# A change to a kernel

A Trainium2 kernel in Tile. Each change is traced through the code before it is run; then its result is given, and at the end why.

## The inputs

From the reference program:

~~~python
D_MODEL = 1024
BATCH = 1
SEQ = 256
DEPTH = 2
GRID_W = 64
CTX_LEN = 256
NORM_EPS = 1e-6
ROPE_THETA = 10000.0
Q_BLOCK = 128
GDN_HEADS = 8
GDN_DK = 64
GDN_DV = 64
GDN_CONV = 5
GDN_CHUNK = 64
GDN_QK_W = GDN_HEADS * GDN_DK
GDN_V_W = GDN_HEADS * GDN_DV
MLA_HEADS = 8
MLA_NOPE = 64
MLA_ROPE = 32
MLA_V = 64
MLA_Q_LORA = 256
MLA_KV_LORA = 128
NA_HEADS = 8
NA_DIM = 64
NA_WIN_H = 8
NA_WIN_W = 16
NA_W = NA_HEADS * NA_DIM
GQA_HEADS = 8
GQA_KV_HEADS = 2
GQA_DIM = 64
D_FF = -(-(8 * D_MODEL) // (3 * 256)) * 256
EVEN_SPLITS = (2 * GDN_QK_W + GDN_V_W, GDN_V_W, 2 * GDN_HEADS, 2 * GDN_HEADS, MLA_Q_LORA, MLA_KV_LORA, MLA_ROPE)
ODD_SPLITS = (NA_W, NA_W, NA_W, GQA_HEADS * GQA_DIM, GQA_KV_HEADS * GQA_DIM, GQA_KV_HEADS * GQA_DIM)
IN_EVEN = sum(EVEN_SPLITS)
IN_ODD = sum(ODD_SPLITS)
MIX_EVEN = GDN_V_W + MLA_HEADS * MLA_V
MIX_ODD = NA_W + GQA_HEADS * GQA_DIM
N_EVEN = (DEPTH + 1) // 2
N_ODD = DEPTH // 2
HEAD_DIM = 64
ATTN_WIDTH = D_MODEL // 2
KV_HEADS = 2
def setup_inputs(seed=0):
    out = dict(first_inputs(seed))
    for name, value in second_inputs(seed + 1).items():
        if name != "x":
            out[name + "_2"] = value
    return out
def setup_inputs(seed=0):
    import zlib
    import numpy as np
    out = dict(_drawn_inputs(seed))
    spreads = {}
    factors = {'mla_q_norm': 4.703,
     'mla_kv_norm': 2.98,
     'na_rpb': 12.351,
     'gqa_q_norm': 4.458,
     'gqa_k_norm': 4.477,
     'conv_ln_b_2': 4.665,
     'gdn_out_norm': 2.921}
    for name, (base, spread) in spreads.items():
        noise = np.random.default_rng([zlib.crc32(name.encode()), seed]).standard_normal(out[name].shape)
        drawn = base * np.exp(spread * noise) if base else spread * noise
        out[name] = jnp.asarray(drawn.astype(out[name].dtype))
    for name, factor in factors.items():
        out[name] = (out[name] * factor).astype(out[name].dtype)
    return out
~~~

## The kernel

This version passes the check below. Parts that the changes do not touch are left out, as marked.

~~~python
import math
from contextlib import ExitStack
import numpy as np
import concourse.bass as bass
import concourse.tile as tile
from concourse import mybir
from concourse._compat import with_exitstack
F32 = mybir.dt.float32
FR = mybir.dt.float32r
BF = mybir.dt.bfloat16
I32 = mybir.dt.int32
AF = mybir.ActivationFunctionType
ALU = mybir.AluOpType
AX = mybir.AxisListType
PSUM = bass.MemoryType.PSUM
DRAM = bass.MemoryType.DRAM
D = 1024
S = 256
EPS = 1e-6
NEG = -1.0e30
def _consts():
    packs = {}
    def put(pack, name, a):
        a = np.asarray(a, np.float32).reshape(128, -1)
        packs.setdefault(pack, []).append((name, a))
# ... lines 26 to 43 left out
    def axial(rot):
        t = np.arange(S)
        n = rot // 4
        inv = (10000.0 ** (-(np.arange(n, dtype=np.float32)) / np.float32(n))).astype(np.float32)
        row = (t // 64).astype(np.float32)
        col = (t % 64).astype(np.float32)
        ang = np.concatenate([row[:, None] * inv, col[:, None] * inv], -1).astype(np.float32)
        cs, sn = np.cos(ang.astype(np.float64)), np.sin(ang.astype(np.float64))
        full = np.concatenate([cs, cs, -sn, sn], -1)
        return full.reshape(2, 128, 2 * rot).transpose(1, 0, 2)
# ... lines 54 to 79 left out
CONST, COFF = _consts()
class Ctx:
    pass
def load_const(K, pack, pool):
    t = sbt(K, [128, CONST[pack].shape[1]], F32, "const_" + pack, 1, pool)
    K.nc.gpsimd.dma_start(t, K.ins["const_" + pack])
    K.cst[pack] = t
def const(K, n):
    pack, a, b = COFF[n]
    return K.cst[pack][:, a:b]
def setup(K, tc, ctx, ins, out):
    K.nc = tc.nc
    K.tc = tc
    K.ins = ins
    K.out = out
    K.n = 0
    K.sb = ctx.enter_context(tc.tile_pool(name="sb", bufs=1))
    K.cur = K.sb
    K.dr = ctx.enter_context(tc.tile_pool(name="dr", bufs=1, space=DRAM))
    K.cst = {}
    K.open = []
    K.np = 2
    K.c = lambda n: const(K, n)
def nm(K, s="t"):
    K.n += 1
    return f"{s}{K.n}"
def sbt(K, shape, dt=F32, tag=None, bufs=1, pool=None):
    return (pool or K.sb).tile(shape, dt, name=nm(K, tag or "u"), tag=tag or nm(K, "one"), bufs=bufs)
def cut(K, shape, dt=F32, tag=None, bufs=1):
    return sbt(K, shape, dt, tag, bufs, K.cur)
class Pool:
    def __init__(self, K, name, side="left"):
        self.K, self.name, self.side = K, name, side
    def __enter__(self):
        K = self.K
        self.cm = K.tc.tile_pool(name=nm(K, self.name), bufs=1, reuse_waits="tile", side=self.side)
        p = self.cm.__enter__()
        self.old = K.cur
        K.cur = p
        return p
    def __exit__(self, *a):
        self.K.cur = self.old
        return self.cm.__exit__(*a)
def opened(K, name, side="left"):
    cm = K.tc.tile_pool(name=nm(K, name), bufs=1, reuse_waits="tile", side=side)
    p = cm.__enter__()
    K.open.append((p, cm))
    return p
def closed(K, p):
    for q, cm in K.open:
        if q is p:
            cm.__exit__(None, None, None)
class On:
    def __init__(self, K, pool):
        self.K, self.pool = K, pool
    def __enter__(self):
        self.old, self.K.cur = self.K.cur, self.pool
    def __exit__(self, *a):
        self.K.cur = self.old
class Banks:
    def __init__(self, K, kinds, alias=()):
        self.K, self.kinds, self.alias = K, kinds, dict(alias)
    def __enter__(self):
        K = self.K
        self.cm = K.tc.tile_pool(name=nm(K, "ps"), bufs=1, space=PSUM, reuse_waits="tile")
        K.ps = self.cm.__enter__()
        K.kinds, K.alias = self.kinds, self.alias
    def __exit__(self, *a):
        return self.cm.__exit__(*a)
def bank(K, kind):
    kind = K.alias.get(kind, kind)
    return K.ps.tile([128, 512], F32, name=nm(K, kind), tag=kind, bufs=K.kinds[kind])
def acc(K):
    return bank(K, "acc")
def aux(K):
    return bank(K, "aux")
KG = 2
class Weights:
    def __init__(self, K, pool, rb, hb, tag=""):
        self.K, self.tag = K, tag
        self.raws, self.parts, self.nr = [], [], 0
        self.pool = pool
        self.add(pool, rb, hb)
    def add(self, pool, rb, hb):
        self.raws.append((pool, rb))
        self.parts.append((pool, hb))
        self.order()
    def drop(self):
        self.raws.pop()
        self.parts.pop()
        self.order()
    def order(self):
        def spread(xs):
            at = [((i + 0.5) / n, j) for j, (_, n) in enumerate(xs) for i in range(n)]
            return [xs[j] for _, j in sorted(at)]
        self.ro, self.po = spread(self.raws), spread(self.parts)
    def tiles(self):
        K = self.K
        rp, rn = self.ro[self.nr % len(self.ro)]
        pp, pn = self.po[self.nr % len(self.po)]
        self.nr += 1
        return (sbt(K, [128, KG, 512], F32, "wraw", rn, rp), sbt(K, [128, KG, 512], FR, "whi" + self.tag, pn, pp),
                sbt(K, [128, KG, 512], FR, "wlo" + self.tag, pn, pp))
    def cut(self, raw, hi, lo, eng):
        self.K.nc.scalar.copy(hi, raw)
        (eng or self.K.nc.vector).tensor_tensor(lo, raw, hi.bitcast(F32), op=ALU.subtract)
    def load(self, w, kt0, nk, c0, wd, eng=None):
        raw, hi, lo = self.tiles()
        self.K.nc.sync.dma_start(raw[:, :nk, :wd],
                                 w[kt0 * 128:(kt0 + nk) * 128, c0:c0 + wd].rearrange("(k p) n -> p k n", p=128))
        self.cut(raw[:, :nk, :wd], hi[:, :nk, :wd], lo[:, :nk, :wd], eng)
        return hi, lo
    def load2(self, wa, wb, kt0, c0):
        raw, hi, lo = self.tiles()
        for i, w in enumerate((wa, wb)):
            self.K.nc.sync.dma_start(raw[:, :, i * 256:(i + 1) * 256],
                                     w[kt0 * 128:(kt0 + KG) * 128, c0:c0 + 256].rearrange("(k p) n -> p k n", p=128))
        self.cut(raw, hi, lo, None)
        return hi, lo
def split(K, hi, lo, src, hi_eng=None):
    nc = K.nc
    (hi_eng or nc.scalar.copy)(hi, src)
    nc.vector.tensor_tensor(lo, src, hi.bitcast(F32), op=ALU.subtract)
def newton(K, v, post=1.0, tag=""):
# ... lines 204 to 216 left out
    return y
def rsqrt(K, ss, scale, eps, post=1.0, tag=""):
    p, n = ss.shape[0], ss.shape[-1]
    v = sbt(K, [128, 1 if n == 1 else 64], F32, "rsv%d" % (n == 1) + tag, 2)[:, :n][:p]
    K.nc.vector.tensor_scalar(v, ss, float(scale), float(eps), op0=ALU.mult, op1=ALU.add)
    return newton(K, v, post, tag)
def rstd2(K, ss, tag=""):
    v = sbt(K, [128, 1], F32, "rsv1" + tag, 2)
    K.nc.vector.tensor_scalar(v, ss[:, 0:1], ss[:, 1:2], D * EPS, op0=ALU.add, op1=ALU.add)
    return newton(K, v, math.sqrt(D), tag)
def mod_begin(K):
# ... lines 228 to 230 left out
    e = sbt(K, [128, 8, 2])
    nc.scalar.activation(e, cc, AF.Tanh, scale=0.5)
    s = sbt(K, [128, 8, 2])
    nc.vector.scalar_tensor_tensor(s, e, 1.0, cc, op0=ALU.add, op1=ALU.mult)
# ... lines 235 to 240 left out
    K.grow = [[K.dr.tile([2, D], F32, name=f"grow{l}{i}") for i in range(2)] for l in range(2)]
    K.modc = [sbt(K, [128, 2, 48]) for l in range(2)]
def mod_chunk(K, W, pool, l, n, both=False):
    nc = K.nc
    ps = bank(K, "gv")
    row = sbt(K, [5, 512], F32, "mrow", 1, pool)
    nc.gpsimd.dma_start(row[4:5, :], K.ins["b_mod"][l, n * 512:(n + 1) * 512].unsqueeze(0))
    for g in range(0, 8, KG):
        hi, lo = W.load(K.ins["w_mod"][l], g, KG, n * 512, 512, nc.gpsimd if both and g % 4 else None)
        for k in range(KG):
            kt = g + k
            nc.tensor.matmul(ps[:4, :], K.cl[:, kt, :], hi[:, k, :], start=(kt == 0), stop=False)
            nc.tensor.matmul(ps[:4, :], K.cl[:, kt, :], lo[:, k, :], start=False, stop=(kt == 7))
    nc.scalar.copy(row[:4, :], ps[:4, :])
    sec, half = divmod(n, 2)
    sel = K.c("sel")[:5, :]
    ps = bank(K, "gv")
    if sec in (2, 5):
        i = sec // 3
# ... lines 260 to 268 left out
    dst = K.modc[l][:, :, f0:f0 + 4]
    src = ps[:, :8].rearrange("p (f s) -> p s f", s=2)
    if sec in (1, 4):
        gain = K.col("pre")[:, (l * 2 + sec // 3) * 8 + half * 4:(l * 2 + sec // 3) * 8 + half * 4 + 4]
        nc.vector.scalar_tensor_tensor(dst, src, 1.0, bc(gain, [128, 2, 4], 1), op0=ALU.add, op1=ALU.mult)
    else:
        nc.vector.tensor_copy(dst, src)
def gate_row(K, l, s, i):
    t = cut(K, [128, D])
    K.nc.gpsimd.dma_start(t, K.grow[l][i][s].partition_broadcast(128))
    return t
def coef_mod(K, l, i, s):
    m = K.modc[l]
    sh, sc = 24 * i, 24 * i + 8
    return lambda k: (m[:, s, sc + k:sc + k + 1], m[:, s, sh + k:sh + k + 1])
def rstd_of(K, h, junk, scale=1.0 / D, eps=EPS):
    nc = K.nc
    ss = sbt(K, [128, 1], F32, "ss", 8)
    nc.scalar.activation(junk, h, AF.Square, accum_out=ss)
    return rsqrt(K, ss, scale, eps)
def to_features(K, x, coef, hi, lo, t):
    nc = K.nc
    tk = slice(t * 128, (t + 1) * 128)
    for k4 in range(0, 8, 4):
        ps = aux(K)
        for k in range(4):
            nc.tensor.transpose(ps[:, k * 128:(k + 1) * 128], x[:, (k4 + k) * 128:(k4 + k + 1) * 128], K.ident)
        src = ps.rearrange("p (k t) -> p k t", k=4)
        if coef is not None:
            u = cut(K, [128, 4, 128], F32, "u32", 2)
            for k in range(4):
                a, b = coef(k4 + k)
                nc.scalar.activation(u[:, k, :], ps[:, k * 128:(k + 1) * 128], AF.Identity, scale=a, bias=b)
            src = u
        split(K, hi[:, k4:k4 + 4, tk], lo[:, k4:k4 + 4, tk], src)
def norm_tile(K, h, ss, coef, hi, lo, t, row=None):
    r = rstd2(K, ss, "n")
    x = cut(K, [128, D], F32, "xn", 2)
    for q in range(2):
        cs = slice(q * 512, q * 512 + 512)
        if row is not None:
            K.nc.vector.scalar_tensor_tensor(x[:, cs], h[:, cs], r, row[:, cs], op0=ALU.mult, op1=ALU.mult)
        else:
            K.nc.vector.tensor_scalar_mul(x[:, cs], h[:, cs], r)
    to_features(K, x, coef, hi, lo, t)
def squares(K, h, ss, q, tag="sqj"):
    j = cut(K, [128, 512], F32, tag, 1)
    K.nc.scalar.activation(j, h[:, q * 512:q * 512 + 512], AF.Square, accum_out=ss[:, q:q + 1])
def post_norm(K, G, hdst, after, sq=True, T=2):
    nc = K.nc
    ys, sss = {}, {}
    def consume(c, t, ps):
        if t not in ys:
            ys[t] = cut(K, [128, D], F32, "y", T)
            sss[t] = cut(K, [128, 2], F32, "yss", 4)
        y, ss = ys[t], sss[t]
        cs = slice(c * 512, c * 512 + 512)
        junk = cut(K, [128, 512], F32, "yj", 1)
        nc.scalar.activation(junk, ps, AF.Square, accum_out=ss[:, c:c + 1])
        nc.vector.tensor_tensor(y[:, cs], ps, G(t)[:, cs], op=ALU.mult)
        if c == 1:
            r = rstd2(K, ss, "p")
            s2 = cut(K, [128, 2], F32, "hss", 4)
            h = hdst(t)
            for q in range(2):
                cq = slice(q * 512, q * 512 + 512)
                nc.vector.scalar_tensor_tensor(h[:, cq], y[:, cq], r, h[:, cq], op0=ALU.mult, op1=ALU.add)
                if sq:
                    squares(K, h, s2, q)
            after(t, s2)
    return consume
def mm3(K, ps, ah, al, bh, bl, start, stop):
    mm = K.nc.tensor.matmul
    mm(ps, ah, bh, start=start, stop=False)
    mm(ps, ah, bl, start=False, stop=False)
    mm(ps, al, bh, start=False, stop=stop)
def kts(xh, xl, n=None):
    return [(xh[:, k, :], xl[:, k, :]) for k in range(n or xh.shape[1])]
def by_chunk(nc_, T):
    return [(c, t) for c in range(nc_) for t in range(T)]
def linear_tok(K, W, xs, w, chunks, order, consume, kord=None):
    KT = len(xs)
    kord = kord or list(range(KT))
    ws = {}
    for ci, t in order:
        c0, wd = chunks[ci]
        if ci not in ws:
            gs = sorted({kt // KG for kt in kord}, key=lambda g: min(kord.index(k) for k in range(g * KG, min(KT, g * KG + KG))))
            ws[ci] = {g: W.load(w, g * KG, min(KG, KT - g * KG), c0, wd) for g in gs}
        ps = acc(K)
        tk = slice(t * 128, (t + 1) * 128)
        for i, kt in enumerate(kord):
            wh, wl = ws[ci][kt // KG]
            mm3(K, ps[:, :wd], xs[kt][0][:, tk], xs[kt][1][:, tk], wh[:, kt % KG, :wd], wl[:, kt % KG, :wd],
                i == 0, i == KT - 1)
        consume(ci, t, ps)
def linear_feat(K, W, xh, xl, w, KT, c0, fts, T, consume):
    for i0 in range(0, len(fts), 4):
        nf = min(4, len(fts) - i0)
        f0 = fts[i0]
        ws = [W.load(w, g, min(KG, KT - g), c0 + f0 * 128, nf * 128) for g in range(0, KT, KG)]
        for f in range(nf):
            ps = acc(K)
            fs = slice(f * 128, (f + 1) * 128)
            for kt in range(KT):
                wh, wl = ws[kt // KG]
                mm3(K, ps[:, :T], wh[:, kt % KG, fs], wl[:, kt % KG, fs], xh[:, kt, :T], xl[:, kt, :T],
                    kt == 0, kt == KT - 1)
            consume(f0 + f, ps)
def linear_deep(K, W, src, w, KT, lags, consume):
    G = range(0, KT, KG)
    for c in range(2):
        pss = {t: acc(K) for t in range(len(lags))}
        held = {}
        lag = lags if c else [0] * len(lags)
        for i in range(len(G) + max(lag)):
            if i < len(G):
                nk = min(KG, KT - G[i])
                held[i] = W.load(w, G[i], nk, c * 512, 512) + src(G[i], nk)
            for t in range(len(lags)):
                j = i - lag[t]
                if not 0 <= j < len(G):
                    continue
                wh, wl, xh, xl = held[j]
                tk = slice(t * 128, (t + 1) * 128)
                nk = min(KG, KT - G[j])
                for k in range(nk):
                    mm3(K, pss[t], xh[:, k, tk], xl[:, k, tk], wh[:, k, :], wl[:, k, :],
                        G[j] + k == 0, G[j] + k == KT - 1)
                if j == len(G) - 1:
                    consume(c, t, pss[t])
def feat_split(K, hi, lo, ps, scale=1.0):
    if scale == 1.0:
        return split(K, hi, lo, ps)
    K.nc.scalar.mul(hi, ps, float(scale))
    K.nc.vector.scalar_tensor_tensor(lo, ps, float(scale), hi.bitcast(F32), op0=ALU.mult, op1=ALU.subtract)
def heads_T(K, src, hi, lo, T, scale=1.0):
    ps = aux(K)
    for t in range(T):
        K.nc.tensor.transpose(ps[:, t * 128:(t + 1) * 128], src(t), K.ident)
    feat_split(K, hi, lo, ps[:, :T * 128], scale)
def attend(K, pair, t, score, v, O, scale=1.0):
    nc = K.nc
    sm = cut(K, [128, 2], F32, "sm", 4)
    pts = []
    for hh in range(2):
        h = 2 * pair + hh
        ps, nmx = score(h, t, bank(K, "s"))
        n = ps.shape[-1]
        if nmx is None:
            nmx = cut(K, [128, 1], F32, "nmx", 6)
            nc.vector.tensor_reduce(nmx, ps, axis=AX.X, op=ALU.max, negate=True)
        if scale != 1.0:
            nc.vector.tensor_scalar_mul(nmx, nmx, float(scale))
        p = cut(K, [128, 512], F32, "p", K.np)
        nc.scalar.activation(p[:, :n], ps, AF.Exp, bias=nmx, scale=float(scale), accum_out=sm[:, hh:hh + 1])
        tp = bank(K, "tp")
        for j in range(n // 128):
            nc.tensor.transpose(tp[:, j * 128:(j + 1) * 128], p[:, j * 128:(j + 1) * 128], K.ident)
        pt = cut(K, [128, 512], F32, "pt", K.np)
        if hh:
            nc.vector.tensor_copy(pt[:, :n], tp[:, :n])
        else:
            nc.scalar.copy(pt[:, :n], tp[:, :n])
        pts.append((pt, n // 128))
    po = bank(K, "po")
    for hh in range(2):
        pt, nj = pts[hh]
# ... lines 437 to 441 left out
    nc.vector.tensor_tensor(O.rearrange("p (h d) -> p h d", h=2), po[:, :128].rearrange("p (h d) -> p h d", h=2),
                            bc(r, [128, 2, 64], 2), op=ALU.mult)
def out_features(K, O, hi, lo, k0, t):
    n = O.shape[-1] // 128
    ps = aux(K)
    for k in range(n):
        K.nc.tensor.transpose(ps[:, k * 128:(k + 1) * 128], O[:, k * 128:(k + 1) * 128], K.ident)
    tk = slice(t * 128, (t + 1) * 128)
    split(K, hi[:, k0:k0 + n, tk], lo[:, k0:k0 + n, tk], ps[:, :n * 128].rearrange("p (k t) -> p k t", k=n))
def bc(ap, shape, axis):
    return ap.unsqueeze(axis).to_broadcast(shape)
def l0_inproj_small(K, W):
    ws = [W.load(K.ins["w_in_even"], g, KG, 2048, 448) for g in range(0, 8, KG)]
    pss = [bank(K, k) for k in ("g", "g", "g", "po")]
    for kt in range(8):
        wh, wl = ws[kt // KG]
        for t in range(4):
            tk = slice(t * 128, (t + 1) * 128)
            mm3(K, pss[t][:, :448], K.uh[:, kt, tk], K.ul[:, kt, tk], wh[:, kt % KG, :448], wl[:, kt % KG, :448],
                kt == 0, kt == 7)
    for t in range(4):
        K.nc.scalar.copy(K.small[:, t, :], pss[t][:, :448])
def l0_first_norm(K, mods):
    nc = K.nc
    X = cut(K, [128, 4, D], F32)
# ... lines 467 to 475 left out
    for k in range(8):
        ps = acc(K)
        xk = X[:, :, k * 128:(k + 1) * 128]
        for t in range(4):
            nc.tensor.transpose(ps[:, t * 128:(t + 1) * 128], xk[:, t, :], K.ident)
        ps = ps.rearrange("p (t c) -> p t c", t=4)
# ... lines 482 to 493 left out
def l0_mla(K, O):
    nc = K.nc
    sm = K.small
    qh, ql = cut(K, [128, 2, 512], FR), cut(K, [128, 2, 512], FR)
    ch, cl = cut(K, [128, 512], FR), cut(K, [128, 512], FR)
    kh = [cut(K, [128, 512], FR) for _ in range(2)]
# ... lines 500 to 521 left out
    for k in range(4):
        ps = acc(K)
        for t in range(4):
            nc.tensor.transpose(ps[:, t * 128:(t + 1) * 128], ns[t][:, k * 128:(k + 1) * 128], K.ident)
# ... lines 526 to 530 left out
        g = K.col("mla_qn")[:, k:k + 1] if k < 2 else K.col("mla_kvn")
        h, l = (qh[:, k, :], ql[:, k, :]) if k < 2 else (ch, cl)
        nc.scalar.mul(h, ps, g)
        nc.vector.scalar_tensor_tensor(l, ps, g, h.bitcast(F32), op0=ALU.mult, op1=ALU.subtract)
    WK, WQ = Weights(K, K.cur, 1, 1, "k"), Weights(K, K.cur, 1, 1, "q")
    wkh, wkl = WK.load(K.ins["w_kv"], 0, 2, 0, 512)
    for t in range(4):
        ps = acc(K)
        tk = slice(t * 128, (t + 1) * 128)
        mm3(K, ps, ch[:, tk], cl[:, tk], wkh[:, 1, :], wkl[:, 1, :], True, True)
        nc.scalar.copy(vt[:, t, :], ps)
    scale = 96.0 ** -0.5
    wq = None
    for pair in range(4):
# ... lines 545 to 563 left out
        for t in range(4):
            n = 256 if t < 2 else 512
            def score(h, t, ps):
                q1, q2, k1, k2 = heads[h]
                tk = slice(t * 128, (t + 1) * 128)
                mm3(K, ps[:, :n], q1[:, tk], q2[:, tk], k1[:, :n], k2[:, :n], True, True)
                return ps[:, :n], None
            attend(K, pair, t, score, lambda h, j: vt[:, j, h * 64:(h + 1) * 64],
                   O[:, t, pair * 128:(pair + 1) * 128], scale)
def gdn_conv(K, W, f0, nf, silu):
    nc = K.nc
    cw = K.col("conv").rearrange("p (c j) -> p c j", j=5)
    def consume(f, ps):
        x = K.xcs[f % 2]
        nc.scalar.copy(x[:, :, 2:258], ps.rearrange("p (s t) -> p s t", s=2))
        o = cut(K, [128, 2, 256], F32, "cvo", 2)
        nc.vector.tensor_scalar_mul(o, x[:, :, 0:256], cw[:, f, 0:1])
        for j in range(1, 5):
            nc.vector.scalar_tensor_tensor(o, x[:, :, j:j + 256], cw[:, f, j:j + 1], o, op0=ALU.mult, op1=ALU.add)
        s = cut(K, [128, 512], F32, "cvs", 2)
        of = o.rearrange("p s t -> p (s t)")
        if silu:
            nc.scalar.activation(s, of, AF.Silu)
        else:
            nc.scalar.activation(s, of, AF.Tanh, scale=0.5)
            nc.vector.scalar_tensor_tensor(s, s, 1.0, of, op0=ALU.add, op1=ALU.mult)
        tp = bank(K, "tp")
        for t in range(4):
            nc.tensor.transpose(tp[:, t * 128:(t + 1) * 128], s[:, t * 128:(t + 1) * 128], K.ident)
        dst = K.qkv[f // 4][:, :, (f % 4) * 128:(f % 4 + 1) * 128]
        nc.scalar.mul(dst, tp.rearrange("p (t c) -> p t c", t=4), 1.0 if silu else 0.5)
    linear_feat(K, W, K.uh, K.ul, K.ins["w_in_even"], 8, 0, list(range(f0, f0 + nf)), 512, consume)
def gdn_gate(K, W):
    nc = K.nc
    def consume(ci, t, ps):
        g = cut(K, [128, 512], F32, "cvs", 2)
        e = cut(K, [128, 8, 64], F32, "cvo", 2)
        ef = e.rearrange("p h v -> p (h v)")
        nc.scalar.mul(g, ps, 0.5)
        nc.scalar.activation(ef, g, AF.Tanh)
        nc.vector.scalar_tensor_tensor(ef, ef, 1.0, g, op0=ALU.add, op1=ALU.mult)
        nc.gpsimd.tensor_tensor(e, e, bc(K.row("out_norm"), [128, 8, 64], 1), op=ALU.mult)
        nc.gpsimd.dma_start(K.gated[t], ef)
    linear_tok(K, W, kts(K.uh, K.ul), K.ins["w_in_even"], [(1536, 512)], [(0, t) for t in range(4)], consume)
# ... lines 608 to 631 left out
    nc.scalar.activation(e, ab, AF.Exp, scale=-1.0)
# ... lines 633 to 649 left out
    K.g, K.beta = g, beta
    K.eg, K.ekd, K.glc = [], [], []
    for d, sx in enumerate("fb"):
        gd = g[:, :, d * 8:(d + 1) * 8]
        ps = aux(K)
# ... lines 655 to 671 left out
def gdn_matrices(K):
    nc = K.nc
    for t in (1, 0, 3, 2):
# ... lines 675 to 694 left out
        for d, sx in enumerate("fb"):
            R = cut(K, [128, 8, 64], F32, "gR", 2)
# ... lines 697 to 702 left out
            E = cut(K, [128, 8, 64], F32, "gE", 2)
            nc.scalar.activation(E, ps.rearrange("p (h c) -> p h c", h=8), AF.Exp)
            nc.gpsimd.tensor_tensor(E, E, bc(K.beta[:, t, dh], [128, 8, 64], 2), op=ALU.mult)
            Q = cut(K, [128, 8, 64], F32, "gQ", 2)
# ... lines 707 to 711 left out
def gdn_invert(K):
    nc = K.nc
    L = cut(K, [128, 2, 1024], F32, "gL")
    X = cut(K, [128, 2, 1024], F32, "gX")
    l0 = cut(K, [128, 1024], F32, "b4", 2)
    nc.gpsimd.memset(X, 0.0)
    for d in range(2):
        nc.gpsimd.memset(X[:, d, 0:1024:33], 1.0)
        scr = K.dr.tile([4, 32, 32, 32], F32, name=f"scr{d}")
# ... lines 721 to 736 left out
    for d in (1, 0):
        P = K.P[d]
        scr = K.dr.tile([4, 32, 32, 32], F32, name=f"scx{d}")
# ... lines 740 to 745 left out
        XT = cut(K, [128, 4, 8, 32], F32, "b4", 2)
        Y = cut(K, [128, 4, 8, 32], F32, "b4", 2)
# ... lines 748 to 778 left out
def gdn_operands(K, d, t):
    nc = K.nc
    q, k, v = K.qkv
    P = K.P[d]
# ... lines 783 to 787 left out
    nc.vector.tensor_tensor(ke, tv(k), sc(K.eg[d]), op=ALU.mult)
    nc.vector.tensor_tensor(qe, tv(q), sc(K.eg[d]), op=ALU.mult)
# ... lines 790 to 807 left out
    Q = cut(K, [128, 8, 64], F32, "gQ", 2)
    nc.sync.dma_start(Q, K.Qd[d, t].rearrange("p (h c) -> p h c", h=8))
    return u, wq, kd, Q
def gdn_o(K, t, a, o, ps):
    if (t, a) in K.owritten:
        K.nc.vector.tensor_tensor(K.O[o, t, :], K.O[o, t, :], ps[o], op=ALU.add)
    else:
        K.owritten.add((t, a))
        K.nc.scalar.copy(K.O[o, t, :], ps[o])
# ... lines 817 to 823 left out
        ps = aux(K)
# ... lines 825 to 847 left out
def gdn_run(K):
    K.owritten = set()
    for i in range(4):
        for d in range(2):
            t = i if d == 0 else (1, 0, 3, 2)[i]
            ops = gdn_operands(K, d, t)
            for a in ((0, 1) if d == 0 else (1, 0)):
                gdn_state(K, d, i == 0 and a == d, t, a, *ops, K.S[d])
# ... lines 856 to 879 left out
def ffn_feat(K, W, l, T, hT, between):
    nc = K.nc
    wg, wu = K.ins["w_ffn_gate"][l], K.ins["w_ffn_up"][l]
    for f0 in range(0, 22, 2):
        ps4 = [acc(K) for _ in range(4)]
        def mms(cs, g, wh, wl, js):
            for j in js:
                fs = slice(j % 2 * 256 + j // 2 * 128, j % 2 * 256 + j // 2 * 128 + 128)
                for k in range(KG):
                    mm3(K, ps4[j][:, cs], wh[:, k, fs], wl[:, k, fs], K.uh[:, g + k, cs], K.ul[:, g + k, cs],
                        g + k == 0, g + k == 7)
# ... lines 891 to 903 left out
        between(f0 // 2)
def ffn_tok(K, W, T, xs, ws, nf, act, mh, ml):
    for c0 in range(0, nf, 512):
        wd = min(512, nf - c0)
# ... lines 908 to 910 left out
            def mms(t, g, wh, wl):
                tk = slice(t * 128, (t + 1) * 128)
                for k in range(KG):
                    mm3(K, pt[t][:, :wd], xs[g + k][0][:, tk], xs[g + k][1][:, tk], wh[:, k, :wd], wl[:, k, :wd],
                        g + k == 0, g + k == 7)
# ... lines 916 to 931 left out
def per_head_norm(K, x, H, g):
    nc = K.nc
    sq = cut(K, [128, 8, 64], F32, "phs", 1)
    ss = cut(K, [128, 8], F32, "phn", 2)
    nc.scalar.activation(sq[:, :H], x, AF.Square)
    nc.vector.tensor_reduce(ss[:, :H], sq[:, :H], axis=AX.X, op=ALU.add)
    r = rsqrt(K, ss[:, :H], 1.0 / 64, EPS)
    nc.vector.tensor_tensor(x, x, bc(r, [128, H, 64], 2), op=ALU.mult)
    nc.gpsimd.tensor_tensor(x, x, bc(g, [128, H, 64], 1), op=ALU.mult)
def rope_tok(K, x, H, n, cc, ns, eng, tag):
    hf = n // 2
    a = cut(K, [128, H, n], F32, tag + "a", 1)
    b = cut(K, [128, H, n], F32, tag + "b", 1)
    eng.tensor_tensor(a, x[:, :, :n], bc(cc, [128, H, n], 1), op=ALU.mult)
    eng.tensor_tensor(b[:, :, :hf], x[:, :, hf:n], bc(ns[:, :hf], [128, H, hf], 1), op=ALU.mult)
    eng.tensor_tensor(b[:, :, hf:], x[:, :, :hf], bc(ns[:, hf:], [128, H, hf], 1), op=ALU.mult)
    eng.tensor_tensor(x[:, :, :n], a, b, op=ALU.add)
def pairs_T(K, x, n, hi, lo, tk, scale=1.0):
    ps = aux(K)
    for p in range(n):
        K.nc.tensor.transpose(ps[:, p * 128:(p + 1) * 128], x[:, p * 128:(p + 1) * 128], K.ident)
    feat_split(K, hi[:, :n, tk], lo[:, :n, tk], ps[:, :n * 128].rearrange("p (q t) -> p q t", q=n), scale)
def score_of(K, qh, ql, kh, kl, n, r, tk, ps):
    mm3(K, ps[:, :n], qh[r, tk], ql[r, tk], kh[r, :n], kl[r, :n], True, True)
    return ps[:, :n]
def l1_mixer(K, W, oh, ol):
    nc = K.nc
    w = K.ins["w_in_odd"][0]
    xs = kts(K.uh, K.ul)
    kh, kl = cut(K, [128, 4, 512], FR), cut(K, [128, 4, 512], FR)
    qh, ql = cut(K, [128, 4, 256], FR), cut(K, [128, 4, 256], FR)
# ... lines 963 to 966 left out
    def tok(t):
        return slice(t * 128, (t + 1) * 128)
    def consume(ci, t, ps):
        if ci == 2:
            nc.scalar.copy(vn[:, t, :], ps)
            return
        x = cut(K, [128, 512], F32, "lx", 3)
        if ci == 4:
            nc.scalar.copy(x[:, :256], ps[:, :256])
            nc.gpsimd.tensor_copy(vg[:, t, :], x[:, 128:256])
            xv = x[:, :128].rearrange("p (h d) -> p h d", h=2)
            per_head_norm(K, xv, 2, K.row("gqa_kn"))
            if t >= 2:
                rope_tok(K, xv, 2, 64, rt[:, t - 2, :64], rt[:, t - 2, 64:], nc.gpsimd, "rk")
            kd = cut(K, [128, 2, 2, 64], F32, "lkd", 2)
            nc.vector.tensor_copy(kd, bc(xv, [128, 2, 2, 64], 2))
            pairs_T(K, kd.rearrange("p g x d -> p (g x d)"), 2, gkh, gkl, tok(t))
            return
        nc.scalar.copy(x, ps)
        if ci == 0:
            pairs_T(K, x, 4, qh, ql, tok(t - 2), 0.125)
        elif ci == 1:
            pairs_T(K, x, 4, kh, kl, tok(t))
        else:
            xv = x.rearrange("p (h d) -> p h d", h=8)
            per_head_norm(K, xv, 8, K.row("gqa_qn"))
            rope_tok(K, xv, 8, 64, rt[:, t - 2, :64], rt[:, t - 2, 64:], nc.gpsimd, "rq")
            pairs_T(K, x, 4, gqh, gql, tok(t - 2), 0.125)
    chunks = [(0, 512), (512, 512), (1024, 512), (1536, 512), (2048, 256)]
    O = [cut(K, [128, 1024]) for _ in range(2)]
    def na(t):
        for pair in range(4):
            def score(h, t, ps):
                b = cut(K, [128, 256], F32, "nab", 4)
                nc.gpsimd.dma_start(b, K.ins["rpbx"][h, t * 128:(t + 1) * 128, :])
                r = slice((h % 2) * 64, (h % 2) * 64 + 64)
                ps = score_of(K, qh[:, pair], ql[:, pair], kh[:, pair], kl[:, pair], 512, r, tok(t), ps)
                nc.vector.tensor_tensor(ps[:, 256:], ps[:, 256:], b, op=ALU.add)
                return ps, None
            attend(K, pair, t, score, lambda h, j: vn[:, j, h * 64:h * 64 + 64], O[t][:, pair * 128:(pair + 1) * 128])
    def gqa(t):
        for pair in range(4):
            g = pair // 2
            def score(h, t, ps):
                r = slice((h % 2) * 64, (h % 2) * 64 + 64)
                return score_of(K, gqh[:, pair], gql[:, pair], gkh[:, g], gkl[:, g], 512, r, tok(t), ps), None
            attend(K, pair, t, score, lambda h, j: vg[:, j, g * 64:g * 64 + 64],
                   O[t][:, 512 + pair * 128:640 + pair * 128])
    linear_tok(K, W, xs, w, chunks, [(c, t) for c in (1, 2) for t in range(4)] + [(0, 2), (0, 3)],
               consume)
    na(0)
    linear_tok(K, W, xs, w, chunks, [(4, t) for t in range(4)] + [(3, 2), (3, 3)], consume)
    na(1)
    for t in range(2):
        gqa(t)
        for half in range(2):
            out_features(K, O[t][:, half * 512:half * 512 + 512], oh, ol, half * 4, t)
def rope2_tables(K):
    nc = K.nc
# ... lines 1026 to 1031 left out
    K.rc, K.rs = cut(K, [128, 2, 16]), cut(K, [128, 2, 16])
# ... lines 1033 to 1037 left out
    for sine in (False, True):
# ... lines 1039 to 1051 left out
        else:
            nc.scalar.activation(K.rc[:, :, 0:8], r, AF.Sin)
            nc.vector.tensor_copy(K.rc[:, :, 8:16], K.rc[:, :, 0:8])
def s_conv(K, i, oh, ol):
    nc = K.nc
    dw = K.col("dw").rearrange("p (l c j) -> p l c j", l=2, j=31)
# ... lines 1058 to 1070 left out
    def pool(c, ps):
# ... lines 1072 to 1075 left out
        for lev in range(2 if c == 0 else 4):
            nxt = s[lev % 2]
            last = lev == (1 if c == 0 else 3)
            r = slice(64, 128) if last else slice(0, 128)
            lo = 2 * step - 1
            nc.vector.tensor_tensor(nxt[r, lo:], cur[r, lo:], cur[r, lo - step:272 - step], op=ALU.add)
            prev, cur, step = cur, nxt, 2 * step
        x = cut(K, [128, 256], F32, "plx", 1)
# ... lines 1084 to 1086 left out
        nc.vector.tensor_tensor(x, x, u[:, 16:], op=ALU.subtract)
        po = aux(K)
        for q in range(2):
            r = slice(q * 64, q * 64 + 64)
            nc.tensor.matmul(po[r, :256], gw[r, c, :], x[r, :], start=True, stop=True)
        y = cut(K, [128, 256], F32, "ply", 1)
        nc.vector.tensor_scalar_mul(y, po[:, :256], psc[:, i, c:c + 1])
        split(K, oh[:, 6 + c, :], ol[:, 6 + c, :], y)
    def conv(c):
        o = cv[:, c, :]
        if c == 1:
            nc.gpsimd.tensor_scalar(o, yp[:, c, 0:256], dw[:, i, c, 0:1], dwb[:, i, c:c + 1], op0=ALU.mult, op1=ALU.add)
            for j in range(1, 31):
                m = cut(K, [128, 256], F32, "cvm", 2)
                nc.gpsimd.tensor_scalar(m, yp[:, c, j:j + 256], dw[:, i, c, j:j + 1], None, op0=ALU.mult)
                nc.gpsimd.tensor_tensor(o, o, m, op=ALU.add)
            return
        nc.vector.tensor_scalar(o, yp[:, c, 0:256], dw[:, i, c, 0:1], dwb[:, i, c:c + 1], op0=ALU.mult, op1=ALU.add)
        for j in range(1, 31):
            nc.vector.scalar_tensor_tensor(o, yp[:, c, j:j + 256], dw[:, i, c, j:j + 1], o, op0=ALU.mult, op1=ALU.add)
    def finish():
        y = cut(K, [128, 2, 256])
        back = acc(K)
        for t in range(2):
            tk = slice(t * 128, t * 128 + 128)
            ps = aux(K)
            for c in range(2):
                nc.tensor.transpose(ps[:, c * 128:(c + 1) * 128], cv[:, c, tk], K.ident)
            st, mv = cut(K, [128, 6], F32, "bst", 2), cut(K, [128, 2], F32, "bmv", 2)
            nc.vector.bn_stats(st, ps[:, :256])
            nc.vector.bn_aggr(mv, st)
            r = rsqrt(K, mv[:, 1:2], 1.0, 1e-5)
            x = cut(K, [128, 256], F32, "lnx", 2)
            nc.vector.tensor_scalar(x, ps[:, :256], mv[:, 0:1], r, op0=ALU.subtract, op1=ALU.mult)
            for c in range(2):
                nc.tensor.transpose(back[:, c * 256 + t * 128:c * 256 + t * 128 + 128], x[:, c * 128:(c + 1) * 128], K.ident)
        for c in range(2):
            th, z = cut(K, [128, 256], F32, "cth", 2), cut(K, [128, 256], F32, "cz", 2)
            nc.vector.tensor_scalar(z, back[:, c * 256:c * 256 + 256], lng[:, i, c:c + 1], lnb[:, i, c:c + 1],
                                    op0=ALU.mult, op1=ALU.add)
            nc.scalar.activation(th, z, AF.Tanh, scale=0.5)
            nc.vector.scalar_tensor_tensor(y[:, c, :], th, 1.0, z, op0=ALU.add, op1=ALU.mult)
        for d in range(2):
            po = aux(K)
            for c in range(2):
                nc.tensor.matmul(po[:, :256], pw[:, c, d * 128:(d + 1) * 128], y[:, c, :], start=(c == 0), stop=(c == 1))
            feat_split(K, oh[:, 4 + d, :], ol[:, 4 + d, :], po[:, :256], 0.5)
    def consume(f, ps):
        if f < 2:
            nc.scalar.mul(a[:, f, :], ps[:, :256], 0.5)
        elif f < 4:
            th = cut(K, [128, 256], F32, "cth", 2)
            nc.scalar.activation(th, ps[:, :256], AF.Tanh, scale=0.5)
            nc.vector.scalar_tensor_tensor(yp[:, f - 2, 30:], th, 1.0, a[:, f - 2, :], op0=ALU.add, op1=ALU.mult)
        else:
            pool(f - 4, ps)
    return consume, conv, finish
def s_index(K, U, idx):
    nc = K.nc
    ih, il = cut(K, [128, 256], FR), cut(K, [128, 256], FR)
    wi = cut(K, [128, 2, 16])
    for t in range(2):
        x = U[:, t, 768:1856].rearrange("p (h d) -> p h d", d=64)
        rope_tok(K, x, 17, 16, K.rc[:, t, :], K.rs[:, t, :], nc.vector, "ri")
        nc.vector.tensor_scalar_mul(wi[:, t, :], U[:, t, 1856:1872], 1.0 / 32)
        kd = cut(K, [128, 2, 64], F32, "ikd", 2)
        nc.vector.tensor_copy(kd, bc(U[:, t, 1792:1856], [128, 2, 64], 1))
        pairs_T(K, kd.rearrange("p x d -> p (x d)"), 1, ih.unsqueeze(1), il.unsqueeze(1), slice(t * 128, t * 128 + 128))
    for quad in range(4):
        qs = []
        for x in range(2):
            qh, ql = cut(K, [128, 256], FR, "iqh", 4), cut(K, [128, 256], FR, "iql", 4)
            c0 = 768 + (quad * 2 + x) * 128
            heads_T(K, lambda t: U[:, t, c0:c0 + 128], qh, ql, 2)
            qs.append((qh, ql))
        for t in range(2):
            n = 128 * (t + 1)
            for hh in range(2):
                r = slice(hh * 64, hh * 64 + 64)
                ps = acc(K)
                for x in range(2):
                    mm3(K, ps[:, x * 256:x * 256 + n], qs[x][0][r, t * 128:t * 128 + 128], qs[x][1][r, t * 128:t * 128 + 128],
                        ih[r, :n], il[r, :n], True, True)
                rl = cut(K, [128, 2, 256], F32, "irl", 3)
                nc.scalar.activation(rl[:, :, :n], ps.rearrange("p (x s) -> p x s", x=2)[:, :, :n], AF.Relu)
                for x in range(2):
                    h = quad * 4 + x * 2 + hh
                    if quad == 0 and hh == 0 and x == 0:
                        nc.vector.tensor_scalar_mul(idx[t][:, :n], rl[:, x, :n], wi[:, t, h:h + 1])
                    else:
                        nc.vector.scalar_tensor_tensor(idx[t][:, :n], rl[:, x, :n], wi[:, t, h:h + 1], idx[t][:, :n],
                                                       op0=ALU.mult, op1=ALU.add)
def s_topk(K, t, idx):
    nc = K.nc
    n = 128 * (t + 1)
    ca = K.c("causal").rearrange("p (t s) -> p t s", t=2)[:, t, :n]
    wk = idx[t][:, :n]
    nc.vector.tensor_tensor(wk, wk, ca, op=ALU.add)
    m8 = cut(K, [128, 8], F32, "m8", 2)
    for _ in range(8):
        nc.vector.max(m8, wk)
        nc.vector.match_replace(wk, m8, wk, -3.0e38)
    nc.vector.tensor_scalar(wk, wk, -2.0e38, NEG, op0=ALU.is_gt, op1=ALU.mult)
    nc.vector.tensor_tensor(wk, wk, ca, op=ALU.add)
def s_mixer(K, W, i, xh, xl, oh, ol):
    nc = K.nc
    w = K.ins["w_in_2"][i]
    U = cut(K, [128, 2, 1872])
    idx = [cut(K, [128, 256]) for _ in range(2)]
    chunks = [(1360, 512), (848, 512), (336, 512), (0, 336)]
    def consume(ci, t, ps):
        c0, wd = chunks[ci]
        nc.scalar.copy(U[:, t, c0:c0 + wd], ps[:, :wd])
    xs = kts(xh, xl)
    linear_tok(K, W, xs, w, chunks, by_chunk(3, 2), consume)
    s_index(K, U, idx)
    for t in range(2):
        s_topk(K, t, idx)
    linear_tok(K, W, xs, w, chunks, [(3, 0), (3, 1)], consume)
    kh, kl = cut(K, [128, 2, 256], FR), cut(K, [128, 2, 256], FR)
    qh, ql = cut(K, [128, 4, 256], FR), cut(K, [128, 4, 256], FR)
    for t in range(2):
        x = U[:, t, 0:640].rearrange("p (h d) -> p h d", d=64)
        rope_tok(K, x, 10, 16, K.rc[:, t, :], K.rs[:, t, :], nc.gpsimd, "rq")
        kd = cut(K, [128, 2, 2, 64], F32, "akd", 2)
        nc.vector.tensor_copy(kd, bc(U[:, t, 512:640].rearrange("p (h d) -> p h d", d=64), [128, 2, 2, 64], 2))
        tk = slice(t * 128, t * 128 + 128)
        pairs_T(K, kd.rearrange("p g x d -> p (g x d)"), 2, kh, kl, tk)
        pairs_T(K, U[:, t, 0:512], 4, qh, ql, tk, 0.125)
    cons, conv, finish = s_conv(K, i, oh, ol)
    linear_feat(K, W, xh, xl, w, 8, 1872, list(range(6)), 256, cons)
    conv(1)
    O = [cut(K, [128, 512]) for _ in range(2)]
    def att(t):
        n = 128 * (t + 1)
        for pair in range(4):
            g = pair // 2
            def score(h, t, ps):
                r = slice((h % 2) * 64, (h % 2) * 64 + 64)
                ps = score_of(K, qh[:, pair], ql[:, pair], kh[:, g], kl[:, g], n, r, slice(t * 128, t * 128 + 128), ps)
                nc.vector.tensor_tensor(ps, ps, idx[t][:, :n], op=ALU.add)
                return ps, None
            attend(K, pair, t, score, lambda h, j: U[:, j, 640 + g * 64:704 + g * 64],
                   O[t][:, pair * 128:(pair + 1) * 128])
        out_features(K, O[t], oh, ol, 0, t)
    att(0)
    att(1)
    conv(0)
    finish()
def ple_product(K, W, i, pp):
    nc = K.nc
    ph, pl = cut(K, [128, 2, 256], FR), cut(K, [128, 2, 256], FR)
    pt = cut(K, [128, 2, 256])
    nc.gpsimd.dma_start(pt, K.ins["p_2"][i, 0].rearrange("(t p) f -> p t f", p=128))
    for t in range(2):
        pairs_T(K, pt[:, t, :], 2, ph, pl, slice(t * 128, t * 128 + 128))
    def consume(c, t, ps):
        nc.scalar.copy(pp[:, t, c * 512:c * 512 + 512], ps)
    linear_tok(K, W, kts(ph, pl), K.ins["ple_proj_2"][i], [(0, 512), (512, 512)], by_chunk(2, 2), consume)
def ple(K, W, i, xh, xl, pp, h, after=None, out=None):
    nc = K.nc
    sss = {}
    def consume(c, t, ps):
        cs = slice(c * 512, c * 512 + 512)
        e = cut(K, [128, 512], F32, "ple", 2)
        nc.scalar.activation(e, ps, AF.Tanh, scale=0.5)
        nc.vector.scalar_tensor_tensor(e, e, 1.0, pp[:, t, cs], op0=ALU.add, op1=ALU.mult)
        nc.vector.scalar_tensor_tensor(h[t][:, cs], e, 0.5, h[t][:, cs], op0=ALU.mult, op1=ALU.add)
        if out is not None:
            nc.sync.dma_start(out[0, t * 128:(t + 1) * 128, cs], h[t][:, cs])
        else:
            if t not in sss:
                sss[t] = cut(K, [128, 2], F32, "yss", 4)
            squares(K, h[t], sss[t], c)
            if c == 1:
                after(t, sss[t])
    linear_tok(K, W, kts(xh, xl), K.ins["ple_gate_2"][i], [(0, 512), (512, 512)], by_chunk(2, 2), consume)
@with_exitstack
def body(ctx, tc, ins, out, dbg=None, stop=None):
    K = Ctx()
    setup(K, tc, ctx, ins, out)
    K.dbg = (lambda n, ap: dbg(K, n, ap)) if dbg else (lambda n, ap: None)
# ... lines 1269 to 1272 left out
    K.col = lambda n: cols[:, _COLS[n][0]:_COLS[n][1]]
    load_const(K, "id", K.sb)
    K.ident = K.c("ident")
    rows = sbt(K, [128, ins["rows"].shape[1]])
    nc.gpsimd.dma_start(rows, ins["rows"][0].partition_broadcast(128))
    K.row = lambda n: rows[:, _ROWS[n][0]:_ROWS[n][1]]
    K.Qd = {(d, t): K.dr.tile([128, 512], F32, name=f"Qd{d}{t}") for d in range(2) for t in range(4)}
    K.gated = [K.dr.tile([128, 512], F32, name=f"gated{t}") for t in range(4)]
# ... lines 1281 to 1285 left out
def l0_mixer(K, W, Om):
    nc = K.nc
    with Pool(K, "c0") as c0:
        load_const(K, "l0", c0)
        K.ones = cut(K, [128, 64])
        nc.gpsimd.memset(K.ones, 1.0)
        K.S = [cut(K, [128, 4, 128]) for _ in range(2)]
# ... lines 1293 to 1343 left out
def layer0(K):
    nc = K.nc
    ins = K.ins
    K.W = W = Weights(K, opened(K, "w", "right"), 2, 2)
    pmo = opened(K, "mo", "right")
    Om = sbt(K, [128, 4, 512], pool=pmo)
    with Banks(K, {"g": 3, "s": 2, "tp": 1, "po": 1, "gv": 1}, {"acc": "s", "aux": "g"}):
        l0_mixer(K, W, Om)
    K.ph = opened(K, "h")
    h = [sbt(K, [128, D], pool=K.ph) for _ in range(2)]
    K.px5 = opened(K, "x5")
    K.uh, K.ul = sbt(K, [128, 8, 512], FR, pool=K.px5), sbt(K, [128, 8, 512], FR, pool=K.px5)
    K.phc = opened(K, "hc")
# ... lines 1357 to 1362 left out
    with Banks(K, {"acc": 5, "aux": 2, "gv": 1}):
        with Pool(K, "tmp"):
# ... lines 1365 to 1374 left out
            G = [gate_row(K, 0, s, 0) for s in range(2)]
            linear_tok(K, W, kts(mh, ml), ins["w_out_even"], [(0, 512), (512, 512)], by_chunk(2, 4),
                       post_norm(K, lambda t: G[st(t)], lambda t: hh[t],
                                 lambda t, ss: norm_tile(K, hh[t], ss, coef_mod(K, 0, 1, st(t)), K.uh, K.ul, t), T=4),
# ... lines 1379 to 1381 left out
        with Pool(K, "ff"):
# ... lines 1383 to 1386 left out
            with Pool(K, "ffd"):
                G = [gate_row(K, 0, s, 1) for s in range(2)]
                def src(g, nk):
                    xh, xl = cut(K, [128, KG, 512], FR, "dxh", 3), cut(K, [128, KG, 512], FR, "dxl", 3)
                    split(K, xh[:, :nk], xl[:, :nk], hT[:, g:g + nk, :])
                    return xh, xl
# ... lines 1393 to 1401 left out
def silu_mul(K):
    def act(m, pg, pu):
        K.nc.scalar.activation(m, pg, AF.Silu)
        K.nc.vector.tensor_tensor(m, pu, m, op=ALU.mult)
    return act
def relu_square(K):
    def act(m, p):
        K.nc.scalar.activation(m, p, AF.Relu)
        K.nc.vector.tensor_tensor(m, m, m, op=ALU.mult)
    return act
def mix_banks(K):
    return Banks(K, {"acc": 2, "aux": 1, "s": 2, "tp": 2, "po": 1})
def ffn_banks(K):
    return Banks(K, {"acc": 5, "aux": 3})
def layer1(K, h):
    nc = K.nc
    ins = K.ins
    W = K.W
    K.px = opened(K, "w", "right")
    W.add(K.px, 1, 2)
    with Pool(K, "l1o"):
        load_const(K, "rest", K.cur)
        oh, ol = cut(K, [128, 8, 256], FR), cut(K, [128, 8, 256], FR)
# ... lines 1425 to 1432 left out
        K.uh, K.ul = sbt(K, [128, 8, 256], FR, pool=pa), sbt(K, [128, 8, 256], FR, pool=pa)
        K.pa = pa
        K.px = opened(K, "w", "right")
        W.add(K.px, 2, 5)
        with Pool(K, "tmp"):
            G = gate_row(K, 1, 0, 0)
# ... lines 1439 to 1444 left out
    with Pool(K, "ff"):
# ... lines 1446 to 1449 left out
        with Pool(K, "tmp"):
            G = gate_row(K, 1, 0, 1)
            R = row_tile(K, ins["norm_mix_pre_2"][0])
# ... lines 1453 to 1456 left out
def row_tile(K, ap):
    t = cut(K, [128, D])
    K.nc.gpsimd.dma_start(t, ap.partition_broadcast(128))
    return t
def second(K, h):
    nc = K.nc
    ins = K.ins
    W = K.W
    xh, xl = K.uh, K.ul
# ... lines 1466 to 1470 left out
    for i in range(2):
        with Pool(K, "so"):
# ... lines 1473 to 1487 left out
            with Pool(K, "tmp"):
                G = row_tile(K, ins["norm_mix_post_2"][i])
                R = row_tile(K, ins["norm_mlp_pre_2"][i])
# ... lines 1491 to 1496 left out
        with Pool(K, "ff"):
# ... lines 1498 to 1500 left out
            with Pool(K, "tmp"):
                G = row_tile(K, ins["norm_mlp_post_2"][i])
# ... lines 1503 to 1507 left out
        with Pool(K, "tmp"):
            if i == 0:
                R = row_tile(K, ins["norm_mix_pre_2"][1])
# ... lines 1511 to 1522 left out
_DIRECT = ["x", "ctx", "w_mod", "b_mod", "w_ffn_gate", "w_ffn_up", "w_ffn_down", "w_in_odd", "w_out_odd",
           "p_2", "positions_2", "w_in_2", "conv_pw_2", "pool_w_2", "w_out_2", "w_up_2", "w_down_2",
           "ple_proj_2", "ple_gate_2", "norm_mix_post_2", "norm_mlp_post_2", "norm_mix_pre_2", "norm_mlp_pre_2"]
_SQUEEZE = ["w_in_even", "w_out_even"]
def _cols(v):
    v = np.asarray(v)
    return np.moveaxis(v.reshape(v.shape[:-1] + (-1, 128)), -1, 0)
def _na_index():
    q = np.arange(S)
    qr, qc = q[:, None] // 64, q[:, None] % 64
    kr, kc = q[None, :] // 64, q[None, :] % 64
    start = np.clip(qc - 8, 0, 64 - 16)
    inside = (kc >= start) & (kc < start + 16)
    at = (kr - qr + 7) * 31 + (kc - qc + 15)
    return np.where(inside, at, 15 * 31)
# ... lines 1538 to 1569 left out
_ROWS = {"a_log": (0, 16), "dt_bias": (16, 32), "out_norm": (32, 96), "gqa_qn": (96, 160), "gqa_kn": (160, 224)}
_COLS = {}
# ... lines 1572 to 1576 left out
def kernel(**inputs):
# ... lines 1578 to 1581 left out
    for name, a in _arrays(inputs).items():
        arrays[f"in_{name}_dram"] = a
        ins[name] = nc.dram_tensor(f"in_{name}_dram", a.shape, mybir.dt.from_np(a.dtype), kind="ExternalInput").ap()
    out = nc.dram_tensor("out_0_dram", (1, S, D), F32, kind="ExternalOutput").ap()
# ... lines 1586 to 1590 left out
~~~

## The check

Each version is built for the chip and then run in the instruction-level simulator with its race detector on. The run must end, and the outputs must be finite and agree with the reference within bounds. A version can fail by a data race, a semaphore race, a deadlock, NaN or inf, wrong values, a read of memory that it has not written, or a refusal by the build. The simulator fills memory that was never written with NaN and refuses most reads of bytes that still belong to an earlier tile. Tile gives a tile its slot at its first write; tiles of one tag take their slots in the order in which the code first writes them, while other ready work may be reordered; a deadlock over slots is found when the kernel is built. The race detector takes semaphore waits and drains, with what follows from them, as order. Queue order serves between TensorE's matmuls and transposes, except in the row-tile case below; on another engine it does not order a compute instruction's write after an earlier compute instruction's read, whatever the distance. It also counts as data races, when nothing orders them, two engines on one PSUM bank and 32-partition quadrant, reads included; two matmuls from different row tiles of one tiling mode into one bank and quadrant; and two Pool instructions in which different Q7 cores both read or both write the same 16 partitions, the cores being counted from each operand's start partition. A wait on an engine's compute instruction covers its earlier compute instructions. Most reads of SBUF or PSUM bytes last written under another tensor's name are refused, padding included.

## Change 1, to the kernel above

~~~diff
--- before.py
+++ after.py
@@ -362,12 +362,12 @@
             mm3(K, ps[:, :wd], xs[kt][0][:, tk], xs[kt][1][:, tk], wh[:, kt % KG, :wd], wl[:, kt % KG, :wd],
                 i == 0, i == KT - 1)
         consume(ci, t, ps)
-def linear_feat(K, W, xh, xl, w, KT, c0, fts, T, consume):
+def linear_feat(K, W, xh, xl, w, KT, c0, fts, T, consume, order=None):
     for i0 in range(0, len(fts), 4):
         nf = min(4, len(fts) - i0)
         f0 = fts[i0]
         ws = [W.load(w, g, min(KG, KT - g), c0 + f0 * 128, nf * 128) for g in range(0, KT, KG)]
-        for f in range(nf):
+        for f in order or range(nf):
             ps = acc(K)
             fs = slice(f * 128, (f + 1) * 128)
             for kt in range(KT):
@@ -402,8 +402,8 @@
         return split(K, hi, lo, ps)
     K.nc.scalar.mul(hi, ps, float(scale))
     K.nc.vector.scalar_tensor_tensor(lo, ps, float(scale), hi.bitcast(F32), op0=ALU.mult, op1=ALU.subtract)
-def heads_T(K, src, hi, lo, T, scale=1.0):
-    ps = aux(K)
+def heads_T(K, src, hi, lo, T, scale=1.0, ps=None):
+    ps = aux(K) if ps is None else ps
     for t in range(T):
         K.nc.tensor.transpose(ps[:, t * 128:(t + 1) * 128], src(t), K.ident)
     feat_split(K, hi, lo, ps[:, :T * 128], scale)
@@ -1157,13 +1157,13 @@
         for x in range(2):
             qh, ql = cut(K, [128, 256], FR, "iqh", 4), cut(K, [128, 256], FR, "iql", 4)
             c0 = 768 + (quad * 2 + x) * 128
-            heads_T(K, lambda t: U[:, t, c0:c0 + 128], qh, ql, 2)
+            heads_T(K, lambda t: U[:, t, c0:c0 + 128], qh, ql, 2, ps=bank(K, "tp"))
             qs.append((qh, ql))
         for t in range(2):
             n = 128 * (t + 1)
             for hh in range(2):
                 r = slice(hh * 64, hh * 64 + 64)
-                ps = acc(K)
+                ps = bank(K, "s")
                 for x in range(2):
                     mm3(K, ps[:, x * 256:x * 256 + n], qs[x][0][r, t * 128:t * 128 + 128], qs[x][1][r, t * 128:t * 128 + 128],
                         ih[r, :n], il[r, :n], True, True)
@@ -1198,11 +1198,13 @@
         c0, wd = chunks[ci]
         nc.scalar.copy(U[:, t, c0:c0 + wd], ps[:, :wd])
     xs = kts(xh, xl)
-    linear_tok(K, W, xs, w, chunks, by_chunk(3, 2), consume)
+    cons, conv, finish = s_conv(K, i, oh, ol)
+    linear_feat(K, W, xh, xl, w, 8, 1872, list(range(4)), 256, cons, [1, 3, 0, 2])
+    linear_tok(K, W, xs, w, chunks, by_chunk(2, 2), consume)
     s_index(K, U, idx)
     for t in range(2):
         s_topk(K, t, idx)
-    linear_tok(K, W, xs, w, chunks, [(3, 0), (3, 1)], consume)
+    linear_tok(K, W, xs, w, chunks, [(2, 0), (2, 1), (3, 0), (3, 1)], consume)
     kh, kl = cut(K, [128, 2, 256], FR), cut(K, [128, 2, 256], FR)
     qh, ql = cut(K, [128, 4, 256], FR), cut(K, [128, 4, 256], FR)
     for t in range(2):
@@ -1213,9 +1215,9 @@
         tk = slice(t * 128, t * 128 + 128)
         pairs_T(K, kd.rearrange("p g x d -> p (g x d)"), 2, kh, kl, tk)
         pairs_T(K, U[:, t, 0:512], 4, qh, ql, tk, 0.125)
-    cons, conv, finish = s_conv(K, i, oh, ol)
-    linear_feat(K, W, xh, xl, w, 8, 1872, list(range(6)), 256, cons)
     conv(1)
+    conv(0)
+    linear_feat(K, W, xh, xl, w, 8, 1872, [4, 5], 256, cons)
     O = [cut(K, [128, 512]) for _ in range(2)]
     def att(t):
         n = 128 * (t + 1)
@@ -1230,9 +1232,8 @@
                    O[t][:, pair * 128:(pair + 1) * 128])
         out_features(K, O[t], oh, ol, 0, t)
     att(0)
+    finish()
     att(1)
-    conv(0)
-    finish()
 def ple_product(K, W, i, pp):
     nc = K.nc
     ph, pl = cut(K, [128, 2, 256], FR), cut(K, [128, 2, 256], FR)
~~~

### Trace

1. The hunks in the diff's order.
   - `linear_feat` gains `order=None`; the inner loop runs over `order or range(nf)`. It touches `acc` banks and the order of `consume`.
   - `heads_T` gains `ps=None` and can take a bank from its caller.
   - `s_index`: `heads_T` now uses `bank(K, "tp")`, and the scores use `bank(K, "s")` in place of `acc(K)`.
   - `s_mixer` head: `s_conv` is built first. `linear_feat` runs features 0..3 in order `[1, 3, 0, 2]`. The first `linear_tok` shrinks from `by_chunk(3, 2)` to `by_chunk(2, 2)`.
   - `s_mixer` middle: the second `linear_tok` becomes `[(2, 0), (2, 1), (3, 0), (3, 1)]`.
   - `conv(0)` moves up beside `conv(1)`, and features `[4, 5]` are computed after both.
   - `finish()` moves between `att(0)` and `att(1)`; the tail `conv(0)` and `finish()` go.

2. `linear_feat` with an order. For `list(range(4))`, `i0` takes only 0, `nf = 4`, `f0 = 0`; `ws` holds 4 loads (g = 0, 2, 4, 6) of 512 columns from 1872. The trips are f = 1, 3, 0, 2, with `fs` 128:256, 384:512, 0:128, 256:384. Does `consume` get its operands in time? f = 1 writes `a[:, 1, :]`; f = 3 reads `a[:, f - 2, :]`, which is `a[:, 1]`, and writes `yp[:, 1, 30:]`. f = 0 writes `a[:, 0]`; f = 2 reads it and writes `yp[:, 0, 30:]`. Each read follows its write in code, so Tile tracks it.

3. The second call passes `[4, 5]`: `f0 = 4`, `nf = 2`, `order` None, columns from 1872 + 512 = 2384, width 256. `consume(4)` and `consume(5)` call `pool(0)` and `pool(1)`. `range(6)` formerly made one group of four and one of two, with that same second group. The weight columns are the same.

4. `conv(1)` and `conv(0)` read `yp[:, c, 0:256]` up to `yp[:, c, 30:286]`. Columns 30 on come from features 3 and 2, now earlier in the code. The first 30 columns are set in left-out lines of `s_conv`, which itself runs earlier. `cv[:, c, :]` is written by both before `finish()` reads `cv[:, c, tk]`. No operand is lost.

5. PSUM in `s_index`. `mix_banks` gives acc 2, aux 1, s 2, tp 2, po 1, which is 8 banks. The call site's `Banks` stands in left-out lines of `second`, but `attend` in the same mixer asks for `"s"`, `"tp"` and `"po"`, so those kinds exist there. `heads_T` fills 256 columns of `tp`, all [128, 128] transposes, then reads them by ScalarE and VectorE. `ps` is a [128, 512] F32 bank, so `ps.rearrange("p (x s) -> p x s", x=2)` still fits, and `[:, :, :n]` reads columns written at `x * 256`.

6. Does a row-tile conflict arise in an `s` bank? Within one `ps`, both x use the same `r` (0:64 or 64:128). The next `hh` takes the other slot, and the one after that waits for the Relu that reads the first. Matmuls of two row tiles therefore never share a bank while in flight; the Trainium skill's PSUM page names that as the case software must keep apart, and the tile release closes it here.

7. The shrunken projection. `chunks = [(1360, 512), (848, 512), (336, 512), (0, 336)]`. The index decides the columns of `U`:
   - chunk 0 writes 1360:1872;
   - chunk 1 writes 848:1360;
   - chunk 2 writes 336:848;
   - chunk 3 writes 0:336.
   `by_chunk(2, 2)` is (0,0), (0,1), (1,0), (1,1). Before `s_index`, `U[:, t, 848:1872]` is therefore written, and nothing below 848.

8. Which columns does `s_index` read? `x = U[:, t, 768:1856].rearrange("p (h d) -> p h d", d=64)` has 17 heads: 16 query heads at 768:1792 and the key at 1792:1856. Head 0 lies at 768:832, head 1 at 832:896. Suspicion: are 768:848 written by anyone first? Writers of `U` are `consume` and the in-place rope. `U = cut(K, [128, 2, 1872])` is a fresh tile with a single-use tag, `s_conv` is not given it, and `consume` writes only `c0:c0 + wd`. The 80 columns 768:848 belong to chunk 2, which now comes after `s_index` and `s_topk`. The suspicion holds.

9. The first reader, at t = 0: `rope_tok(K, x, 17, 16, ...)` does `eng.tensor_tensor(a, x[:, :, :n], ...)` with n = 16. Head 0 reads 768:784 and head 1 reads 832:848, both entirely unwritten. Head 2, at 896, is written. The next two lines read the same 16-column ranges, and the last writes `a + b` back there. Later `heads_T` at quad 0, x = 0 transposes `U[:, t, 768:896]`, where 784:832 also remains unwritten.

10. Can scheduling rescue it? Tile's dependencies come from the traced order. Chunk 2's `consume` writes `U[:, t, 336:848]` after the traced reads, so it is a write after a read and waits for them. No schedule can put the data there first. In memory those bytes either were never written, and hold NaN, or belong to an earlier tile at that address, and are refused. For i = 1 the same read occurs again.

11. Correction to the scope in step 9: chunk 2 later overwrites 768:848, but the index scores in `idx` have already been formed from the bad heads, so the late write mends nothing. The attention's own columns, 0:768, are complete before the second rope on `U[:, t, 0:640]` and before V at 640:768.

12. `finish()` between `att(0)` and `att(1)`: `back = acc(K)` holds one of two acc banks, and `aux` has one slot used in turn, with `ps` read by `bn_stats` and `tensor_scalar` before the next take. `oh[:, 4 + d]` is disjoint from the `oh` rows 0..3 of `out_features` and rows 6, 7 of `pool`. No cycle is visible.

13. Weighing. The reordered features, the banks and the moved convolutions close on their lines. The one certain fault is that `rope_tok` in `s_index` reads `U` columns 768:784 and 832:848 before chunk 2 writes them, on every schedule. The forecast is a refused read of unwritten or stale memory at that rope; NaN further on would be its consequence if the read itself were let through.

Verdict before the run: it reads memory that it has not written, or goes out of bounds (chance of passing: 2 in 100).

### Result

The version read memory that it had not written, or went out of bounds.

~~~text
RuntimeError: Attempt to read data for sbuf tensor u2563_11816 (id: 1887) accessed memory that's potentially conflicting with
  - u2231_10233 (line 107, id: 1621)
~~~

## Trying a fix

Steps 8 to 10 found this fault. The refused tensor u2563_11816 is untagged, as `U` is, so it is likely `U`; the bytes still belong to the earlier u2231_10233. Chunk 2 must supply columns 768:848 before `s_index`. Only the two call lists are at fault.

~~~diff
--- before.py
+++ after.py
@@ -1201,9 +1201,9 @@
     cons, conv, finish = s_conv(K, i, oh, ol)
     linear_feat(K, W, xh, xl, w, 8, 1872, list(range(4)), 256, cons, [1, 3, 0, 2])
-    linear_tok(K, W, xs, w, chunks, by_chunk(2, 2), consume)
+    linear_tok(K, W, xs, w, chunks, by_chunk(3, 2), consume)
     s_index(K, U, idx)
     for t in range(2):
         s_topk(K, t, idx)
-    linear_tok(K, W, xs, w, chunks, [(2, 0), (2, 1), (3, 0), (3, 1)], consume)
+    linear_tok(K, W, xs, w, chunks, [(3, 0), (3, 1)], consume)
     kh, kl = cut(K, [128, 2, 256], FR), cut(K, [128, 2, 256], FR)
     qh, ql = cut(K, [128, 4, 256], FR), cut(K, [128, 4, 256], FR)
~~~

With `by_chunk(3, 2)`, `U[:, t, 336:1872]` is written before the rope reads from 768 on, and chunk 3 still supplies 0:336 before the attention. No tile, bank or byte is added. The early features, the `s` and `tp` banks, both convolutions and the early `finish()` stay. What remains is a second fault hidden behind the first, in the left-out setup of `s_conv` or in the bank rotation; the printed lines show none. Chance of passing: 90 in 100.

The patched version passed the check.

The run confirms that chunk 2 before `s_index` cures the fault in the simulator; the patched version was not run on a chip. It gives up the deferral of chunk 2, 336:848, where a separate 80-column chunk at 768 would keep most of it. "Only the two call lists are at fault" is too wide: the first list is; the second would merely repeat chunk 2. No hunk was tested alone.

## Why change 1 failed

The deciding rule is the stated check: most reads of bytes last written under another tensor's name are refused. In the kernel before the change, `by_chunk(3, 2)` stood before the same reads and supplied 768:848. The code settles the harm: a chip would rope and score head 0 wholly and head 1 partly from stale SBUF, giving a wrong index.

The trace in hindsight. The forecast of a refused read at the rope was right in kind; the message names no instruction. Steps 7 to 10 decided it, and they hold: two chunks reach down to 848, the index heads start at 768, and the traced order keeps chunk 2 behind the reads.

Steps 2 and 4 leaned on left-out lines of `s_conv`, and step 5 on the unseen `Banks` call. The pass of the patched version, with the same feature order, banks and moved convolutions, settles those doubts for the simulator only.

To carry over. When a projection's column chunks are deferred past a consumer, compare the consumer's exact column range with the chunk bounds: a range that overlaps a deferred chunk anywhere reads columns that the chunk has not yet written.
